# The dt projection recomputed in plain fp32 with its outputs spread over the four 32-partition groups of one PSUM bank, with the matching rstd scaling and token transposes

A Trainium2 kernel in Tile, reviewed for correctness before it was run.

## The reference

~~~python
import jax, jax.numpy as jnp
from jax import lax
import numpy as np
D_MODEL = 1024
BATCH = 1
SEQ = 1024
DEPTH = 1
DEC_BATCH = 8
DEC_SEQ = 8
PAST_LEN = 8192
PAGE_SIZE = 128
D_MIX = D_MODEL
A_HEADS = 4
A_WIDTH = D_MIX // 4
A_HEAD_DIM = A_WIDTH // A_HEADS
CHUNK = 128
B_WIDTH = D_MIX // 4
CONV_B = 3
C_WIDTH = D_MIX // 2
SSM_HEAD_DIM = 64
SSM_HEADS = C_WIDTH // SSM_HEAD_DIM
SSM_GROUPS = 2
SSM_HPG = SSM_HEADS // SSM_GROUPS
D_STATE = 128
CONV_C = 4
SSD_CHUNK = 128
SSM_CONV_DIM = C_WIDTH + 2 * SSM_GROUPS * D_STATE
D_FF = 4 * D_MODEL
EPS = 1e-5
D_IN = 2 * A_WIDTH + 3 * B_WIDTH + C_WIDTH + SSM_CONV_DIM + SSM_HEADS
kernel_name = "hybrid_chunkmlp_shortconv_ssd_decoder_step"
def rmsnorm(x, g):
    xf = x.astype(jnp.float32)
    y = xf * lax.rsqrt(jnp.mean(xf * xf, axis=-1, keepdims=True) + EPS)
    return (y * g.astype(jnp.float32)).astype(x.dtype)
def causal_dwconv(inp, prev, w, b=None):
    K = w.shape[0]
    T = inp.shape[1]
    full = jnp.concatenate([prev.astype(inp.dtype), inp], axis=1)
    out = full[:, 0:T] * w[0]
    for k in range(1, K):
        out = out + full[:, k:k + T] * w[k]
    if b is not None:
        out = out + b
    return out, full[:, T:]
def chunk_mlp(u, v, w_s, b_s):
    bsz, T, _ = u.shape
    n_c = -(-T // CHUNK)
    pad = n_c * CHUNK - T
    vp = jnp.pad(v, ((0, 0), (0, pad), (0, 0))).reshape(bsz, n_c, CHUNK, A_HEADS, A_HEAD_DIM)
    mask = jnp.tril(jnp.ones((CHUNK, CHUNK), dtype=bool))
    wm = jnp.where(mask[None], w_s, jnp.zeros((), w_s.dtype))
    s = jnp.einsum('hts,bcshe->bcthe', wm, vp) + jnp.transpose(b_s)[None, None, :, :, None]
    s = s.reshape(bsz, n_c * CHUNK, A_WIDTH)[:, :T]
    return u * s
def ssd(x, dt, A, Bm, Cm, h0):
    bsz, T = x.shape[0], x.shape[1]
    L = min(SSD_CHUNK, T)
    n_c = -(-T // L)
    pad = n_c * L - T
    padt = lambda a: jnp.pad(a, [(0, 0), (0, pad)] + [(0, 0)] * (a.ndim - 2))
    xs = padt(x).reshape(bsz, n_c, L, SSM_GROUPS, SSM_HPG, SSM_HEAD_DIM)
    dts = padt(dt).reshape(bsz, n_c, L, SSM_GROUPS, SSM_HPG)
    Bs = padt(Bm).reshape(bsz, n_c, L, SSM_GROUPS, D_STATE)
    Cs = padt(Cm).reshape(bsz, n_c, L, SSM_GROUPS, D_STATE)
    a = dts * A.reshape(SSM_GROUPS, SSM_HPG)
    cum = jnp.cumsum(a, axis=2)
    tril = jnp.tril(jnp.ones((L, L), dtype=bool))[None, None, :, :, None, None]
    seg = cum[:, :, :, None] - cum[:, :, None, :]
    decay = jnp.exp(jnp.where(tril, seg, -jnp.inf))
    cb = jnp.einsum('bctgn,bcsgn->bctsg', Cs, Bs)
    wts = cb[..., None] * decay * dts[:, :, None]
    y_diag = jnp.einsum('bctsgk,bcsgkp->bctgkp', wts, xs)
    decay_end = jnp.exp(cum[:, :, -1:] - cum)
    states = jnp.einsum('bcsgn,bcsgk,bcsgkp->bcgkpn', Bs, decay_end * dts, xs)
    chunk_decay = jnp.exp(cum[:, :, -1])
    def step(h, inp):
        st, dec = inp
        return dec[..., None, None] * h + st, h
    h_init = h0.reshape(bsz, SSM_GROUPS, SSM_HPG, SSM_HEAD_DIM, D_STATE)
    h_final, h_starts = lax.scan(step, h_init,
                                 (jnp.moveaxis(states, 1, 0), jnp.moveaxis(chunk_decay, 1, 0)))
    h_starts = jnp.moveaxis(h_starts, 0, 1)
    y_off = jnp.einsum('bctgn,bcgkpn->bctgkp', Cs, h_starts) * jnp.exp(cum)[..., None]
    y = (y_diag + y_off).reshape(bsz, n_c * L, SSM_HEADS, SSM_HEAD_DIM)[:, :T]
    return y, h_final.reshape(bsz, SSM_HEADS, SSM_HEAD_DIM, D_STATE)
def layer(x, conv_prev, sconv_prev, ssm_prev, g1, w_in, w_s, b_s, conv_w, sconv_w, sconv_b,
          dt_bias, a_log, d_skip, ssm_norm, w_out, g2, w_ff1, w_ff2):
    bsz, T, _ = x.shape
    h = rmsnorm(x, g1)
    proj = h @ w_in
    cuts = np.cumsum([A_WIDTH, A_WIDTH, B_WIDTH, B_WIDTH, B_WIDTH, C_WIDTH, SSM_CONV_DIM])
    u, v, bgate, cgate, hb, z, xbc, dt_raw = jnp.split(proj, cuts, axis=-1)
    u = jax.nn.gelu(u, approximate=False)
    v = jax.nn.gelu(v, approximate=False)
    ya = chunk_mlp(u, v, w_s, b_s)
    v_rows = v[:, ((T - 1) // CHUNK) * CHUNK:]
    conv_out, conv_new = causal_dwconv(cgate * hb, conv_prev, conv_w)
    yb = bgate * conv_out
    xbc_c, sconv_new = causal_dwconv(xbc, sconv_prev, sconv_w, sconv_b)
    xbc_c = jax.nn.silu(xbc_c)
    xs, Bm, Cm = jnp.split(xbc_c, [C_WIDTH, C_WIDTH + SSM_GROUPS * D_STATE], axis=-1)
    xs = xs.reshape(bsz, T, SSM_HEADS, SSM_HEAD_DIM).astype(jnp.float32)
    Bm = Bm.reshape(bsz, T, SSM_GROUPS, D_STATE).astype(jnp.float32)
    Cm = Cm.reshape(bsz, T, SSM_GROUPS, D_STATE).astype(jnp.float32)
    dt = jax.nn.softplus(dt_raw.astype(jnp.float32) + dt_bias.astype(jnp.float32))
    A = -jnp.exp(a_log.astype(jnp.float32))
    y, ssm_new = ssd(xs, dt, A, Bm, Cm, ssm_prev.astype(jnp.float32))
    y = y + d_skip.astype(jnp.float32)[:, None] * xs
    y = y.reshape(bsz, T, C_WIDTH).astype(x.dtype)
    yc = rmsnorm(y * jax.nn.silu(z), ssm_norm)
    x = x + jnp.concatenate([ya, yb, yc], axis=-1) @ w_out
    f = jnp.square(jax.nn.relu(rmsnorm(x, g2) @ w_ff1))
    x = x + f @ w_ff2
    return x, v_rows, conv_new, sconv_new, ssm_new.astype(x.dtype)
def trunk(x, conv0, sconv0, ssm0, norm1, w_in, w_s, b_s, conv_w, ssm_conv_w, ssm_conv_b,
          dt_bias, a_log, d_skip, ssm_norm, w_out, norm2, w_ff1, w_ff2, final_norm):
    vs, cs, scs, ss = [], [], [], []
    for l in range(DEPTH):
        x, v_rows, c_new, sc_new, s_new = layer(
            x, conv0[l], sconv0[l], ssm0[l], norm1[l], w_in[l], w_s[l], b_s[l], conv_w[l],
            ssm_conv_w[l], ssm_conv_b[l], dt_bias[l], a_log[l], d_skip[l], ssm_norm[l],
            w_out[l], norm2[l], w_ff1[l], w_ff2[l])
        vs.append(v_rows); cs.append(c_new); scs.append(sc_new); ss.append(s_new)
    y = rmsnorm(x, final_norm)
    return y, jnp.stack(vs), jnp.stack(cs), jnp.stack(scs), jnp.stack(ss)
def setup_inputs(seed: int = 0) -> dict:
    key = jax.random.key(seed)
    ks = jax.random.split(key, 24)
    nrm = lambda k, shape, s: jax.random.normal(k, shape, jnp.float32) * s
    dt0 = jnp.exp(jax.random.uniform(ks[10], (DEPTH, SSM_HEADS), jnp.float32)
                  * (np.log(0.1) - np.log(0.001)) + np.log(0.001))
    return {
        "x_prompt": nrm(ks[0], (BATCH, SEQ, D_MODEL), 1.0),
        "x_sample": nrm(ks[1], (DEC_BATCH, DEC_SEQ, D_MODEL), 1.0),
        "state_conv": nrm(ks[2], (DEPTH, DEC_BATCH, CONV_B - 1, B_WIDTH), 0.5),
        "state_ssm_conv": nrm(ks[3], (DEPTH, DEC_BATCH, CONV_C - 1, SSM_CONV_DIM), 1.0),
        "state_ssm": nrm(ks[4], (DEPTH, DEC_BATCH, SSM_HEADS, SSM_HEAD_DIM, D_STATE), 0.1),
        "norm1": 1.0 + nrm(ks[5], (DEPTH, D_MODEL), 0.02),
        "w_in": nrm(ks[6], (DEPTH, D_MODEL, D_IN), D_MODEL ** -0.5),
        "w_s": nrm(ks[7], (DEPTH, A_HEADS, CHUNK, CHUNK), CHUNK ** -0.5),
        "b_s": nrm(ks[8], (DEPTH, A_HEADS, CHUNK), 0.1),
        "conv_w": nrm(ks[9], (DEPTH, CONV_B, B_WIDTH), CONV_B ** -0.5),
        "ssm_conv_w": nrm(ks[11], (DEPTH, CONV_C, SSM_CONV_DIM), CONV_C ** -0.5),
        "ssm_conv_b": nrm(ks[12], (DEPTH, SSM_CONV_DIM), 0.02),
        "dt_bias": dt0 + jnp.log(-jnp.expm1(-dt0)),
        "a_log": jnp.log(jax.random.uniform(ks[13], (DEPTH, SSM_HEADS), jnp.float32, 1.0, 16.0)),
        "d_skip": 1.0 + nrm(ks[14], (DEPTH, SSM_HEADS), 0.02),
        "ssm_norm": 1.0 + nrm(ks[15], (DEPTH, C_WIDTH), 0.02),
        "w_out": nrm(ks[16], (DEPTH, D_MIX, D_MODEL), D_MIX ** -0.5),
        "norm2": 1.0 + nrm(ks[17], (DEPTH, D_MODEL), 0.02),
        "w_ff1": nrm(ks[18], (DEPTH, D_MODEL, D_FF), D_MODEL ** -0.5),
        "w_ff2": nrm(ks[19], (DEPTH, D_FF, D_MODEL), D_FF ** -0.5),
        "final_norm": 1.0 + nrm(ks[20], (D_MODEL,), 0.02),
    }
def reference(x_prompt, x_sample, state_conv, state_ssm_conv, state_ssm, norm1, w_in, w_s, b_s,
              conv_w, ssm_conv_w, ssm_conv_b, dt_bias, a_log, d_skip, ssm_norm, w_out, norm2,
              w_ff1, w_ff2, final_norm):
    bp = x_prompt.shape[0]
    dtp = x_prompt.dtype
    conv0 = jnp.zeros((DEPTH, bp, CONV_B - 1, B_WIDTH), dtp)
    sconv0 = jnp.zeros((DEPTH, bp, CONV_C - 1, SSM_CONV_DIM), dtp)
    ssm0 = jnp.zeros((DEPTH, bp, SSM_HEADS, SSM_HEAD_DIM, D_STATE), dtp)
    y_prompt, chunk_v_prompt, conv_prompt, ssm_conv_prompt, ssm_prompt = trunk(
        x_prompt, conv0, sconv0, ssm0, norm1, w_in, w_s, b_s, conv_w, ssm_conv_w, ssm_conv_b,
        dt_bias, a_log, d_skip, ssm_norm, w_out, norm2, w_ff1, w_ff2, final_norm)
    y_sample, chunk_v_sample, conv_sample, ssm_conv_sample, ssm_sample = trunk(
        x_sample, state_conv, state_ssm_conv, state_ssm, norm1, w_in, w_s, b_s, conv_w,
        ssm_conv_w, ssm_conv_b, dt_bias, a_log, d_skip, ssm_norm, w_out, norm2, w_ff1, w_ff2,
        final_norm)
    return (y_prompt, y_sample, chunk_v_prompt, conv_prompt, ssm_conv_prompt, ssm_prompt,
            chunk_v_sample, conv_sample, ssm_conv_sample, ssm_sample)
_drawn_inputs = setup_inputs
def setup_inputs(seed=0):
    import zlib
    import numpy as np
    out = dict(_drawn_inputs(seed))
    spreads = {}
    factors = {'d_skip': 5.107, 'ssm_norm': 4.669, 'norm2': 3.635, 'final_norm': 8.776, 'b_s': 5.525}
    for name, (base, spread) in spreads.items():
        noise = np.random.default_rng([zlib.crc32(name.encode()), seed]).standard_normal(out[name].shape)
        drawn = base * np.exp(spread * noise) if base else spread * noise
        out[name] = __import__('jax').numpy.asarray(drawn.astype(out[name].dtype))
    for name, factor in factors.items():
        out[name] = (out[name] * factor).astype(out[name].dtype)
    return out
~~~

## The kernel before

This version passed the check below.

Parts that the change does not touch are left out, as marked.

~~~python
import itertools
from contextlib import ExitStack
import concourse.bass as bass
import concourse.tile as tile
from concourse import mybir
F32 = mybir.dt.float32
F32R = mybir.dt.float32r
BF16 = mybir.dt.bfloat16
AF = mybir.ActivationFunctionType
ALU = mybir.AluOpType
PSUM = bass.MemoryType.PSUM
DRAM = bass.MemoryType.DRAM
P = 128
D = 1024
KT = D // P
SEQ = 1024
NB = 8
NJ = 8
TS = NB * NJ
T = SEQ + TS
L = 128
NC = SEQ // L
H = 8
HD = 64
NF = 32
EPS = 1e-5
CH = ((0, 364), (364, 364), (728, 360))
NH = T // 2
NQ = NH // 2
FB = 4
NFB = NF // FB
# ... lines 32 to 37 left out
NT = 4
NW = NQ // NT
NR = 32
PCOLS = {}
def _layout():
    o = 0
    for name, n in (("g1", 8), ("wdt", 64), ("eps", 1), ("ones", 128), ("dtb", 8), ("alog", 8), ("sconvw", 32),
                    ("sconvb", 8), ("ident", 128), ("tri", 128), ("btri", 64), ("btrid", 64),
                    ("bones", 64), ("bmask", 8), ("mask4", 4), ("cmask", 120), ("eye64", 64), ("eye2", 8), ("sst", 192),
                    ("convw", 6), ("cst", 32), ("dskip", 4), ("g2", 8), ("gf", 8), ("snorm", 4),
                    ("bs", 4), ("bss", 4), ("wst", 512), ("wsst", 256)):
# ... lines 49 to 51 left out
PC = _layout()
PC_A = PCOLS["eps"][0] + 1
PC_B = PCOLS["convw"][0]
PC_W = PCOLS["wst"][0]
HC = (0, 256, 1024)
N_WARM = 8
F_BG, F_CG, F_HB, F_Z, F_XS, F_B, F_C = 4, 6, 8, 10, 14, 18, 20
F_U, F_V = 0, 2
W_IN_ORDER = (F_B, F_B + 1, F_C, F_C + 1, F_XS, F_XS + 1, F_XS + 2, F_XS + 3, F_CG, F_HB, F_BG, F_CG + 1,
              F_HB + 1, F_BG + 1, F_Z, F_Z + 1, F_Z + 2, F_Z + 3, F_V, F_V + 1, F_U, F_U + 1)
def body(nc, tc, I, O):
    ctx = ExitStack()
    V, S, G, PE, SY = nc.vector, nc.scalar, nc.gpsimd, nc.tensor, nc.sync
    const = ctx.enter_context(tc.tile_pool(name="const", bufs=1))
    wstp = ctx.enter_context(tc.tile_pool(name="wstp", bufs=2))
    whlp = ctx.enter_context(tc.tile_pool(name="whlp", bufs=2))
    bigp = ctx.enter_context(tc.tile_pool(name="bigp", bufs=1))
    midp = ctx.enter_context(tc.tile_pool(name="midp", bufs=8))
    statp = ctx.enter_context(tc.tile_pool(name="statp", bufs=1))
    dram = ctx.enter_context(tc.tile_pool(name="dram", bufs=1, space=DRAM))
    cp = const.tile([P, PC_W], F32, name="cp")
    big = bigp.tile([P, KT * 2 * T], F32R, name="big")
# ... lines 74 to 76 left out
    def load_w(src):
        st = wstp.tile([P, 1024], F32, name="wst")
        SY.dma_start(out=st, in_=src)
        return st
    def split_w(st, cuts=(0, 1024), pool=None):
        w = (pool or whlp).tile([P, 2, 1024], F32R, name="whl")
        for a, b in zip(cuts, cuts[1:]):
            S.copy(out=w[:, 0, a:b], in_=st[:, a:b])
            V.tensor_tensor(out=w[:, 1, a:b], in0=st[:, a:b], in1=w[:, 0, a:b].bitcast(F32),
                            op=ALU.subtract)
        return w
    w_plan = [I["w_in"][f] for f in W_IN_ORDER] + [I["w_out"][f] for f in range(KT)] * 2
    w_st, w_sp = {}, {}
    w_pos = [0]
    def w_load(i):
        if i < len(w_plan) and i not in w_st:
            w_st[i] = load_w(w_plan[i])
    def w_split(i):
        if i < len(w_plan) and i not in w_sp:
            w_sp[i] = split_w(w_st[i], HC if i == 0 else (0, 1024))
    def next_w():
# ... lines 98 to 104 left out
        return w_sp[i]
    def mm3(ps, w, k, xt, c0, n, start, stop):
        hi, lo = w[:, 0, k * P:(k + 1) * P], w[:, 1, k * P:(k + 1) * P]
        xh, xl = xt[:, 0, c0:c0 + n], xt[:, 1, c0:c0 + n]
        PE.matmul(ps[:, :n], hi, xh, start=start, stop=False)
        PE.matmul(ps[:, :n], lo, xh, start=False, stop=False)
        PE.matmul(ps[:, :n], hi, xl, start=False, stop=stop)
    def gemm_units(w, xts, ks, evac, hooks=(), first=None):
        for c, (c0, n) in enumerate(CH):
            ps = first if first is not None and c == 0 else gp.tile([P, 512], F32, name="gps", tag="g")
            for i, k in enumerate(ks):
                mm3(ps, w, k, xts[k], c0, n, i == 0, i == len(ks) - 1)
            if c < len(hooks):
                hooks[c]()
            evac(c, ps)
            yield
    def gemm(w, xts, ks, evac, hooks=(), first=None):
        for _ in gemm_units(w, xts, ks, evac, hooks, first):
            pass
    def gemm_k_outer(w, xts, ks, evac):
        pss = [gp.tile([P, 512], F32, name="gps", tag="g") for _ in CH]
        for i, k in enumerate(ks):
            for ps, (c0, n) in zip(pss, CH):
                mm3(ps, w, k, xts[k], c0, n, i == 0, i == len(ks) - 1)
        for c, ps in enumerate(pss):
            evac(c, ps)
    def rms_scale(psums, tp, ttag, ss, dst, nfeat, parts=True):
        if parts:
            hi = tp.tile([P, T], F32R, name="rhi", tag=ttag)
            lo = tp.tile([P, T], F32R, name="rlo", tag=ttag)
            S.copy(out=hi, in_=ss)
            V.tensor_tensor(out=lo, in0=ss, in1=hi.bitcast(F32), op=ALU.subtract)
            for ps, (c0, n) in zip(psums, CH):
                PE.matmul(ps[:, :n], ones, hi[:, c0:c0 + n], start=True, stop=False)
                PE.matmul(ps[:, :n], ones, lo[:, c0:c0 + n], start=False, stop=True)
        v = tp.tile([P, T], F32, name="rv", tag=ttag)
        t = tp.tile([P, T], F32, name="rt", tag=ttag)
        for ps, (c0, n) in zip(psums, CH):
            if not parts:
                PE.matmul(ps[:, :n], C("ones"), ss[:, c0:c0 + n], start=True, stop=True)
            S.activation(out=t[:, c0:c0 + n], in_=ps[:, :n], func=AF.Ln, bias=C("eps"),
                         scale=1.0 / nfeat)
            V.tensor_scalar(out=v[:, c0:c0 + n], in0=ps[:, :n], scalar1=1.0 / nfeat, scalar2=EPS,
                            op0=ALU.mult, op1=ALU.add)
        S.activation(out=dst, in_=t, func=AF.Exp, scale=-0.5)
        for c0, n in CH:
            cs = slice(c0, c0 + n)
            V.tensor_tensor(out=t[:, cs], in0=dst[:, cs], in1=dst[:, cs], op=ALU.mult)
            V.scalar_tensor_tensor(out=t[:, cs], in0=t[:, cs], scalar=-0.5, in1=v[:, cs],
# ... lines 154 to 157 left out
    tmpp = p1.enter_context(tc.tile_pool(name="tmpp", bufs=2))
    cbp = p1.enter_context(tc.tile_pool(name="cbp", bufs=2))
    catp = p1.enter_context(tc.tile_pool(name="catp", bufs=2))
    sml = p1.enter_context(tc.tile_pool(name="sml", bufs=1))
    pps = ExitStack()
    gp = pps.enter_context(tc.tile_pool(name="gp", bufs=3, space=PSUM))
    ap = pps.enter_context(tc.tile_pool(name="ap", bufs=5, space=PSUM))
    ones = const.tile([P, P], F32R, name="onesr")
    def aslots():
        return [ap.tile([P, 512], F32, name="aps", tag="a") for _ in CH]
    ss = statp.tile([P, T], F32, name="ss")
    rstd = statp.tile([P, T], F32, name="rstd")
    wdt = sml.tile([P, KT, 32], F32R, name="wdt")
    wd = C("wdt").rearrange("p (k m) -> p k m", m=8)
    zz = sml.tile([P, KT, 16], F32, name="zz")
    G.memset(zz, 0.0)
    V.tensor_copy(out=wdt[:, :, 16:32], in_=zz)
    warm = tmpp.tile([P, 512], BF16, name="warm", tag="t")
    G.memset(warm, 0.0)
    wps = ap.tile([P, 512], F32, name="aps", tag="a")
    for i in range(N_WARM):
        PE.matmul(wps, warm[:, :P], warm, start=i == 0, stop=i == N_WARM - 1)
    xg = []
    xts = []
    for k in range(KT):
        xt = midp.tile([P, 1112], F32, name="xt", tag="mid")
        xts.append(xt)
        if k == 0:
            SY.dma_start(out=xt[:, :364], in_=I["xT"][k][:, :364])
            S.dma_start(out=cp[:, :PC_A], in_=I["cpack"][:, :PC_A])
            st0 = w_st[0] = wstp.tile([P, 1024], F32, name="wst")
# ... lines 189 to 191 left out
            SY.dma_start(out=xt[:, :T], in_=I["xT"][k])
        if k == 1:
            SY.dma_start(out=st0[:, HC[1]:], in_=w_plan[0][:, HC[1]:])
    w_load(1)
    SY.dma_start(out=cp[:, PC_A:PC_B], in_=I["cpack"][:, PC_A:PC_B])
    SY.dma_start(out=cp[:, PC_B:], in_=I["cpack"][:, PC_B:PC_W])
    def square(k):
        xt = xts[k][:, :T]
        S.activation(out=ss if k == 0 else xt, in_=xt, func=AF.Square)
    def add_square(k):
        if k > 0:
            V.tensor_tensor(out=ss, in0=ss, in1=xts[k][:, :T], op=ALU.add)
    for k in range(KT):
        xt = xts[k]
        b = big[:, k * 2 * T:(k + 1) * 2 * T].rearrange("p (h t) -> p h t", h=2)
        g = C("g1")[:, k:k + 1]
        for a, e in (((0, 364), (364, T)) if k == 0 else ((0, T),)):
            if k > 2:
                S.activation(out=b[:, 0, a:e], in_=xt[:, a:e], func=AF.Identity, scale=g)
            else:
                V.tensor_scalar(out=b[:, 0, a:e], in0=xt[:, a:e], scalar1=g, scalar2=None, op0=ALU.mult)
        if k == 0:
            w_split(0)
        V.scalar_tensor_tensor(out=b[:, 1], in0=xt[:, :T], scalar=g, in1=b[:, 0].bitcast(F32),
                               op0=ALU.mult, op1=ALU.subtract)
        if k == 0:
            V.tensor_copy(out=wdt[:, :, 0:8], in_=wd)
            V.tensor_tensor(out=wdt[:, :, 8:16], in0=wd, in1=wdt[:, :, 0:8].bitcast(F32),
                            op=ALU.subtract)
        if k:
            square(k - 1)
        if k > 2:
            add_square(k - 2)
        xg.append(b)
    w_split(1)
    square(KT - 1)
    add_square(KT - 2)
    add_square(KT - 1)
    def evac_mul(c, ps, dst, rhs=None):
        rhs = rstd if rhs is None else rhs
        c0, n = CH[c]
        V.tensor_tensor(out=dst[:, c0:c0 + n], in0=ps[:, :n], in1=rhs[:, c0:c0 + n], op=ALU.mult)
    def pad_parts(buf, pad, src, c):
        c0, n = CH[c]
        if c < 2:
            return [(buf[:, pad + c0:pad + c0 + n], src[:, :n], lambda a: a[:, c0:c0 + n])]
        m, w = SEQ - c0, NJ + pad
        sb = buf[:, pad + SEQ:pad + SEQ + NB * w].rearrange("p (b w) -> p b w", w=w)
        rows = lambda a: a.rearrange("p (b w) -> p b w", w=NJ)
        return [(buf[:, pad + c0:pad + SEQ], src[:, :m], lambda a: a[:, c0:SEQ]),
                (sb[:, :, pad:], rows(src[:, m:n]), lambda a: rows(a[:, SEQ:T]))]
    def evac_pad(c, ps, buf, pad, rhs=None):
        rhs = rstd if rhs is None else rhs
        for o, i, tok in pad_parts(buf, pad, ps, c):
            V.tensor_tensor(out=o, in0=i, in1=tok(rhs), op=ALU.mult)
    S.copy(out=ones, in_=C("ones"))
    stC = sml.tile([P, 8, 27], F32, name="stC")
    xcS = sml.tile([P, 8, TS], F32, name="xcS")
    mids = {}
    def conv_c(i, buf):
        sb = buf[:, 3 + SEQ:].rearrange("p (b w) -> p b w", w=11)
        G.tensor_copy(out=stC[:, i, 0:3], in_=buf[:, SEQ:SEQ + 3])
        G.tensor_copy(out=stC[:, i, 3:27].rearrange("p (b w) -> p b w", w=3), in_=sb[:, :, 8:11])
        o = midp.tile([P, 1112], F32, name="xc", tag="mid")
# ... lines 256 to 265 left out
    def new_buf(pad, prev):
        w = NJ + pad
        buf = cbp.tile([P, 1115], F32, name="cb", tag="cb")
        G.memset(buf[:, 0:pad], 0.0)
        G.tensor_copy(out=buf[:, pad + SEQ:pad + SEQ + NB * w].rearrange("p (b w) -> p b w", w=w)[:, :, 0:pad],
                      in_=prev.rearrange("p (b w) -> p b w", w=pad))
        return buf
    def proj_c(i, hooks=()):
        buf = new_buf(3, C("sst")[:, i * 24:(i + 1) * 24])
        gemm(next_w(), xg, range(KT), lambda c, ps: evac_pad(c, ps, buf, 3), hooks)
        conv_c(i, buf)
    ps0 = [gp.tile([P, 512], F32, name="gps", tag="g") for _ in CH]
    psd = [ap.tile([P, 512], F32, name="aps", tag="a") for _ in CH]
    w0 = next_w()
    for k in range(KT):
        for h in range(2):
            for ps, (c0, n) in zip(ps0, CH):
                PE.matmul(ps[:, :n], w0[:, 0, k * P:(k + 1) * P], xg[k][:, h, c0:c0 + n],
                          start=k == 0 and h == 0, stop=k == KT - 1 and h == 1)
            if h == 0:
                for ps, (c0, n) in zip(ps0, CH):
                    PE.matmul(ps[:, :n], w0[:, 1, k * P:(k + 1) * P], xg[k][:, 0, c0:c0 + n],
                              start=False, stop=False)
            for ps, (c0, n) in zip(psd, CH):
                PE.matmul(ps[:32, :n], wdt[:, k], xg[k][:, h, c0:c0 + n],
                          start=k == 0 and h == 0, stop=k == KT - 1 and h == 1)
    buf = new_buf(3, C("sst")[:, 4 * 24:5 * 24])
    for c in range(3):
        for o, i, tok in pad_parts(buf, 3, ps0[c], c):
            S.copy(out=o, in_=i)
    dtT = tmpp.tile([P, T], F32, name="dtT", tag="t")[:32]
    for ps, (c0, n) in zip(psd, CH):
        S.copy(out=dtT[:, c0:c0 + n], in_=ps[:32, :n])
    buf5 = new_buf(3, C("sst")[:, 5 * 24:6 * 24])
    gemm(next_w(), xg, range(KT), lambda c, ps: evac_pad(c, ps, buf5, 3),
         first=ap.tile([P, 512], F32, name="aps", tag="a"), hooks=[lambda: rms_scale(aslots(), catp, "yb", ss, rstd, D, False)])
    for c in range(3):
        for o, i, tok in pad_parts(buf, 3, ps0[c], c):
            V.tensor_tensor(out=o, in0=o, in1=tok(rstd), op=ALU.mult)
    conv_c(4, buf)
    V.tensor_tensor(out=dtT, in0=dtT, in1=rstd[:32], op=ALU.mult)
    conv_c(5, buf5)
    xb = sml.tile([P, 9, 8], F32, name="xb")
    ee = sml.tile([P, 9, 8], F32, name="ee")
    e2 = sml.tile([P, 9, 8], F32, name="e2")
    s2 = sml.tile([P, 9, 8], F32, name="s2")
    dt = sml.tile([P, 9, 8], F32, name="dt")
    av = sml.tile([P, 9, 8], F32, name="av")
    na = sml.tile([P, 8], F32, name="na")
    dpv = []
    def dt_tokens(cs):
        if not dpv:
            dps = ap.tile([P, 512], F32, name="aps", tag="a")
            dpv.append(dps[:, :72].rearrange("p (c h) -> p c h", h=8))
        for c in cs:
            if c < NC:
                PE.matmul(dpv[0][:, c], dtT[:, c * L:(c + 1) * L], C("eye2")[:32], start=True, stop=True)
            else:
                PE.matmul(dpv[0][:TS, NC], dtT[:, SEQ:T], C("eye2")[:32], start=True, stop=True)
    def softplus():
        dt_tokens((6, 7, 8))
        G.memset(xb, 0.0)
        bias8 = C("dtb").unsqueeze(1).broadcast_to([P, NC, 8])
        V.tensor_tensor(out=xb[:, 0:NC], in0=dpv[0][:, 0:NC], in1=bias8, op=ALU.add)
        V.tensor_tensor(out=xb[:TS, NC], in0=dpv[0][:TS, NC], in1=C("dtb")[:TS], op=ALU.add)
        S.activation(out=ee, in_=xb, func=AF.Abs)
        S.activation(out=ee, in_=ee, func=AF.Exp, scale=-1.0)
        V.tensor_scalar(out=e2, in0=ee, scalar1=2.0, scalar2=None, op0=ALU.add)
        V.reciprocal(out=e2, in_=e2)
        V.tensor_tensor(out=ee, in0=ee, in1=e2, op=ALU.mult)
        V.tensor_tensor(out=s2, in0=ee, in1=ee, op=ALU.mult)
# ... lines 337 to 343 left out
        V.tensor_scalar(out=na, in0=na, scalar1=-1.0, scalar2=None, op0=ALU.mult)
        V.tensor_tensor(out=av, in0=dt, in1=na.unsqueeze(1).broadcast_to([P, 9, 8]), op=ALU.mult)
    asm = sml.tile([TS, NB, 8], F32, name="asm")
    cum = sml.tile([P, 64], F32, name="cum")
    cumS = sml.tile([P, 8], F32, name="cumS")
    cumT = sml.tile([64, L], F32, name="cumT")
    cumTS = sml.tile([8, TS], F32, name="cumTS")
    scr = dram.tile([64, L], F32, name="scr")
    scrS = dram.tile([8, TS], F32, name="scrS")
    ecum = sml.tile([P, 64], F32, name="ecum")
    ecumS = sml.tile([P, 8], F32, name="ecumS")
    cd = sml.tile([P, 64], F32, name="cd")
    cdS = sml.tile([P, NB, 8], F32, name="cdS")
    dend = sml.tile([P, 64], F32, name="dend")
    dendS = sml.tile([TS, 8], F32, name="dendS")
    def cumsums():
        aP = av[:, 0:NC].rearrange("p c h -> p (c h)")
        aS = av[:TS, NC]
        V.tensor_tensor(out=asm, in0=aS.unsqueeze(1).broadcast_to([TS, NB, 8]),
                        in1=C("bmask")[:TS].unsqueeze(2).broadcast_to([TS, NB, 8]), op=ALU.mult)
        cps = ap.tile([P, 512], F32, name="aps", tag="a")
        PE.matmul(cps[:, 0:64], C("tri"), aP, start=True, stop=True)
        PE.matmul(cps[:, 64:128], C("ones"), aP, start=True, stop=True)
        PE.matmul(cps[:, 128:192], C("ones")[:TS], asm.rearrange("p b h -> p (b h)"), start=True, stop=True)
        o = PCOLS["btri"][0]
        PE.matmul(cps[:, 192:200], cp[:TS, o:o + 2 * TS], aS, start=True, stop=True)
        PE.matmul(cps[:TS, 200:208], C("bones")[:TS], aS, start=True, stop=True)
        PE.matmul(cps[:64, 256:384], aP, C("tri"), start=True, stop=True)
        PE.matmul(cps[:8, 384:448], aS, C("btri")[:TS], start=True, stop=True)
        V.tensor_copy(out=cumT, in_=cps[:64, 256:384])
        V.tensor_copy(out=cumTS, in_=cps[:8, 384:448])
# ... lines 375 to 377 left out
        SY.dma_start(out=scrS, in_=cumTS)
        V.tensor_tensor(out=dend, in0=cps[:, 64:128], in1=cum, op=ALU.subtract)
        V.tensor_tensor(out=dendS, in0=cps[:TS, 200:208], in1=cumS[:TS], op=ALU.subtract)
        S.activation(out=dend, in_=dend, func=AF.Exp)
        S.activation(out=dendS, in_=dendS, func=AF.Exp)
# ... lines 383 to 389 left out
    stB = sml.tile([P, 2, 18], F32, name="stB")
    catB = []
    V.tensor_tensor(out=ss, in0=rstd, in1=rstd, op=ALU.mult)
    def proj_b(i):
        cg = tmpp.tile([P, T], F32, name="cg", tag="t")
        yield from gemm_units(next_w(), xg, range(KT),
                              lambda c, ps: evac_mul(c, ps, cg, ss))
        buf = new_buf(2, C("cst")[:, i * 16:(i + 1) * 16])
        yield from gemm_units(next_w(), xg, range(KT),
                              lambda c, ps: evac_pad(c, ps, buf, 2, cg))
        sb = buf[:, 2 + SEQ:2 + SEQ + 80].rearrange("p (b w) -> p b w", w=10)
        G.tensor_copy(out=stB[:, i, 0:2], in_=buf[:, SEQ:SEQ + 2])
        G.tensor_copy(out=stB[:, i, 2:18].rearrange("p (b w) -> p b w", w=2), in_=sb[:, :, 8:10])
        y = catp.tile([P, T], F32, name="yb", tag="yb")
        yield from gemm_units(next_w(), xg, range(KT),
                              lambda c, ps: evac_mul(c, ps, y))
        cv = cbp.tile([P, 1115], F32, name="cv", tag="cb")
        w = C("convw")[:, i * 3:i * 3 + 3]
        W = 1104
        S.activation(out=cv[:, :W], in_=buf[:, 0:W], func=AF.Identity, scale=w[:, 0:1])
        for k in range(1, 3):
            V.scalar_tensor_tensor(out=cv[:, :W], in0=buf[:, k:k + W], scalar=w[:, k:k + 1],
                                   in1=cv[:, :W], op0=ALU.mult, op1=ALU.add)
        V.tensor_tensor(out=y[:, :SEQ], in0=y[:, :SEQ], in1=cv[:, :SEQ], op=ALU.mult)
        V.tensor_tensor(out=y[:, SEQ:].rearrange("p (b w) -> p b w", w=NJ),
                        in0=y[:, SEQ:].rearrange("p (b w) -> p b w", w=NJ),
                        in1=cv[:, SEQ:SEQ + 80].rearrange("p (b w) -> p b w", w=10)[:, :, 2:10],
                        op=ALU.mult)
        catB.append(y)
    p2 = ExitStack()
    ssd = p2.enter_context(tc.tile_pool(name="ssd", bufs=2))
    hT = ssd.tile([P, 512], F32, name="hT", bufs=1)
    ident = C("ident")
    def hp(a):
        return a.rearrange("p (h e) -> p h e", e=HD)
    def bc(a, n):
        return a.unsqueeze(2).broadcast_to([a.shape[0], a.shape[1], n])
    def ssd_front(n, xsrc, bsrc, csrc, dtc, dendc, cumc, dec, mask):
        xps = ap.tile([P, 512], F32, name="aps", tag="a")
        for i in range(4):
            PE.transpose(xps[:n, i * P:(i + 1) * P], xsrc(i), ident)
        bps = ap.tile([P, 512], F32, name="aps", tag="a")
        for g in range(2):
            PE.transpose(bps[:n, g * P:(g + 1) * P], bsrc(g), ident)
            PE.matmul(bps[:n, 256 + g * n:256 + (g + 1) * n], bsrc(g), csrc(g), start=True, stop=True)
        xdt = ssd.tile([P, 512], F32, name="xdt", tag="xdt")
        V.tensor_tensor(out=hp(xdt)[:n], in0=hp(xps)[:n], in1=bc(dtc, HD), op=ALU.mult)
        xw = ssd.tile([P, 512], F32, name="xw", tag="xw")
        V.tensor_tensor(out=hp(xw)[:n], in0=hp(xdt)[:n], in1=bc(dendc, HD), op=ALU.mult)
        bt = ssd.tile([P, 256], F32, name="bt", tag="bt")
        S.copy(out=bt[:n], in_=bps[:n, 0:256])
        cbm = ssd.tile([P, 2 * L], F32, name="cbm", tag="cbm")
        V.tensor_tensor(out=cbm[:n, :2 * n].rearrange("p (g t) -> p g t", t=n),
                        in0=bps[:n, 256:256 + 2 * n].rearrange("p (g t) -> p g t", t=n),
                        in1=mask.unsqueeze(1).broadcast_to([n, 2, n]), op=ALU.mult)
        for h in range(H):
            S.activation(out=dec[:, h], in_=dec[:, h], func=AF.Relu, scale=-1.0, bias=cumc[:, h:h + 1])
        S.activation(out=dec, in_=dec, func=AF.Exp, scale=-1.0)
        for g in range(2):
            V.tensor_tensor(out=dec[:, 4 * g:4 * g + 4], in0=dec[:, 4 * g:4 * g + 4],
                            in1=cbm[:n, g * n:(g + 1) * n].unsqueeze(1).broadcast_to([n, 4, n]),
                            op=ALU.mult)
        return xw, bt, dec, xdt
    def ssd_y(n, dec, xdt):
        yps = ap.tile([P, 512], F32, name="aps", tag="a")
        for h in range(H):
            PE.matmul(yps[:n, h * HD:(h + 1) * HD], dec[:, h], xdt[:n, h * HD:(h + 1) * HD],
                      start=True, stop=True)
        return yps
    def ssd_back(n, yt, xsrc, dst):
        tps = ap.tile([P, 512], F32, name="aps", tag="a")
        for i in range(4):
            if n == P:
                PE.transpose(tps[:, i * n:(i + 1) * n], yt[:, i * P:(i + 1) * P], ident)
            else:
                PE.matmul(tps[:, i * n:(i + 1) * n], yt[:, i * P:(i + 1) * P], C("eye64"), start=True, stop=True)
        for i in range(4):
            V.scalar_tensor_tensor(out=dst(i), in0=xsrc(i), scalar=C("dskip")[:, i:i + 1],
                                   in1=tps[:, i * n:(i + 1) * n], op0=ALU.mult, op1=ALU.add)
    def stages_chunk(c):
        tk = slice(c * L, (c + 1) * L)
        hs = slice(c * 8, (c + 1) * 8)
        st = {}
        def front():
            dec = ssd.tile([P, 8, L], F32, name="dec", tag="dec")
# ... lines 475 to 479 left out
        def middle():
            xw, bt, dec, xdt = st["f"]
            yps = ssd_y(L, dec, xdt)
            yt = ssd.tile([P, 512], F32, name="yt", tag="yt")
            if c == 0:
                S.copy(out=yt, in_=yps)
            else:
                ops = ap.tile([P, 512], F32, name="aps", tag="a")
                for g in range(2):
                    PE.matmul(ops[:, g * 256:(g + 1) * 256], mids[6 + g][:, tk],
                              hT[:, g * 256:(g + 1) * 256], start=True, stop=True)
                V.tensor_tensor(out=hp(yt), in0=hp(ops), in1=bc(ecum[:, hs], HD), op=ALU.mult)
                V.tensor_tensor(out=yt, in0=yt, in1=yps, op=ALU.add)
            sps = ap.tile([P, 512], F32, name="aps", tag="a")
            for g in range(2):
                PE.matmul(sps[:, g * 256:(g + 1) * 256], bt[:, g * P:(g + 1) * P],
                          xw[:, g * 256:(g + 1) * 256], start=True, stop=True)
            if c == 0:
                S.copy(out=hT, in_=sps)
            else:
                V.tensor_tensor(out=hp(hT), in0=hp(hT), in1=bc(cd[:, hs], HD), op=ALU.mult)
                V.tensor_tensor(out=hT, in0=hT, in1=sps, op=ALU.add)
            if c == NC - 1:
                S.dma_start(out=O["ssm_p"], in_=hT)
            st["y"] = yt
# ... lines 505 to 507 left out
    def stages_sample():
        st = {}
        def front():
            dec = ssd.tile([P, 8, L], F32, name="dec", tag="dec")[:TS, :, :TS]
            SY.dma_start(out=dec, in_=scrS.rearrange("h t -> (h t)").partition_broadcast(TS).rearrange(
                "p (h t) -> p h t", t=TS))
            xw, bt, _, xdt = ssd_front(TS, lambda i: xcS[:, i], lambda g: xcS[:, 4 + g],
                                       lambda g: xcS[:, 6 + g], dt[:TS, NC], dendS, cumS[:TS], dec,
                                       C("btri")[:TS])
            yps = ssd_y(TS, dec, xdt)
            yt = ssd.tile([TS, 512], F32, name="ytS", bufs=1)
            S.copy(out=yt, in_=yps[:TS])
            bx = ssd.tile([P, 2, 768], F32R, name="bx", bufs=1)
            for src, n, tag, div, o in ((bt, 256, "xw", 1, 0), (xw, 512, "hh", 2, 256)):
                hl = ssd.tile([P, 2, n], F32R, name="hl", tag=tag, bufs=2 if tag == "xw" else 1)[:TS]
                S.copy(out=hl[:, 0], in_=src[:TS])
                V.tensor_tensor(out=hl[:, 1], in0=src[:TS], in1=hl[:, 0].bitcast(F32), op=ALU.subtract)
                for q in range(2):
                    for i in range(4):
# ... lines 527 to 529 left out
            ch = ssd.tile([P, 2, 2, TS], F32R, name="ch", bufs=1)
            S.copy(out=ch[:, :, 0], in_=c32)
            V.tensor_tensor(out=ch[:, :, 1], in0=c32, in1=ch[:, :, 0].bitcast(F32), op=ALU.subtract)
            st.update(bx=bx, ch=ch, yt=yt)
        def batch(b):
            def run():
                if b == 0:
                    st["o"] = ap.tile([P, 512], F32, name="aps", tag="a")
                ops = st["o"]
                h0 = ssd.tile([P, 512], F32, name="h0", tag="h0", bufs=2)
                SY.dma_start(out=h0, in_=I["h0"][b])
                hh = ssd.tile([P, 2, 512], F32R, name="hh", tag="hh", bufs=1)
                S.copy(out=hh[:, 0], in_=h0)
                G.tensor_tensor(out=hh[:, 1], in0=h0, in1=hh[:, 0].bitcast(F32), op=ALU.subtract)
                cm = ssd.tile([P, 2, 2 * TS], F32R, name="cm", tag="cm")
                m = C("cmask")[:, TS - NJ * (b + 1):2 * TS - NJ * (b + 1)]
                G.tensor_tensor(out=cm.rearrange("p g (h t) -> p (g h) t", t=TS),
                                in0=st["ch"].rearrange("p g h t -> p (g h) t").bitcast(F32),
                                in1=m.unsqueeze(1).broadcast_to([P, 4, TS]), op=ALU.mult)
                for g in range(2):
                    e = slice(g * 256, (g + 1) * 256)
                    PE.matmul(ops[:, e], cm[:, g], hh[:, 0, e], start=b == 0 and g == 0, stop=False,
                              skip_group_check=True)
                    PE.matmul(ops[:TS, e], cm[:, g, :TS], hh[:, 1, e], start=False,
                              stop=b == NB - 1 and g == 1, skip_group_check=True)
                q = b // 4
                bm = ssd.tile([P, 256], F32R, name="bm", tag="bm")
                V.tensor_scalar(out=bm, in0=st["bx"][:, q, :256].bitcast(F32), scalar1=C("mask4")[:, b % 4:b % 4 + 1],
                                scalar2=None, op0=ALU.mult)
                sps = ap.tile([P, 512], F32, name="aps", tag="a")
                for g in range(2):
                    PE.matmul(sps[:, g * 256:(g + 1) * 256], bm[:, g * P:(g + 1) * P],
                              st["bx"][:, q, 256 + g * 256:512 + g * 256], start=True, stop=True)
                V.tensor_tensor(out=hp(h0), in0=hp(h0), in1=bc(cdS[:, b], HD), op=ALU.mult)
                V.tensor_tensor(out=h0, in0=h0, in1=sps, op=ALU.add)
                S.dma_start(out=O["ssm_s"][b], in_=h0)
            return run
        def back():
            yo = ssd.tile([P, 512], F32, name="yo", tag="yt")
            V.tensor_tensor(out=hp(yo), in0=hp(st["o"]), in1=bc(ecumS, HD), op=ALU.mult)
            V.tensor_tensor(out=yo[:TS], in0=yo[:TS], in1=st["yt"], op=ALU.add)
            ssd_back(TS, yo, lambda i: xcS[:, i], lambda i: mids[i][:, SEQ:T])
        return [front] + [batch(b) for b in range(NB)] + [back]
    cs = [stages_chunk(c) for c in range(NC)]
    sm = stages_sample()
    order = [sm[0], cs[0][0], cs[1][0]]
    for c in range(NC):
        order.append(cs[c][1])
        if c:
            order.append(cs[c - 1][2])
        order.append(sm[c + 1])
        if c + 2 < NC:
            order.append(cs[c + 2][0])
    order += [cs[NC - 1][2], sm[-1]]
    zs = []
    def proj_z(i):
        z = tmpp.tile([P, T], F32, name="z", tag="t")
# ... lines 587 to 590 left out
    def gate(i):
# ... lines 592 to 595 left out
        else:
            sq = tmpp.tile([P, T], F32, name="sq", tag="t")
# ... lines 598 to 619 left out
    am = p3.enter_context(tc.tile_pool(name="am", bufs=1))
    rstc = am.tile([P, T], F32, name="rstc")
# ... lines 622 to 627 left out
    cw = am.tile([P, PC - PC_W], F32, name="cw")
    SY.dma_start(out=cw, in_=I["cpack"][:, PC_W:])
    wm = am.tile([P, 4, L], F32, name="wm")
    V.tensor_tensor(out=wm, in0=cw[:, :4 * L].rearrange("p (h t) -> p h t", t=L),
                    in1=C("tri").unsqueeze(1).broadcast_to([P, 4, L]), op=ALU.mult)
    wms = am.tile([TS, 4, TS], F32, name="wms")
    V.tensor_tensor(out=wms, in0=cw[:TS, 4 * L:].rearrange("p (h t) -> p h t", t=TS),
                    in1=C("btri")[:TS].unsqueeze(1).broadcast_to([TS, 4, TS]), op=ALU.mult)
    vt = am.tile([P, NC, 256], F32, name="vt")
    vts = am.tile([TS, 256], F32, name="vts")
    sT = am.tile([P, NC, 256], F32, name="sT")
    sTs = am.tile([TS, 256], F32, name="sTs")
    vs = []
    def proj_v(i, hooks):
        v = midp.tile([P, 1112], F32, name="v", tag="mid")
# ... lines 643 to 645 left out
    def turn(i):
        v = vs[i]
        for q in range(2):
            tps = ap.tile([P, 512], F32, name="aps", tag="a")
# ... lines 650 to 653 left out
        tps = ap.tile([P, 512], F32, name="aps", tag="a")
        PE.transpose(tps[:TS, :P], v[:, SEQ:T], ident)
        S.copy(out=vts[:, i * P:(i + 1) * P], in_=tps[:TS, :P])
    def mix(i):
        for hh in range(2):
            h = 2 * i + hh
            es = slice(h * HD, (h + 1) * HD)
            mps = ap.tile([P, 512], F32, name="aps", tag="a")
# ... lines 662 to 665 left out
            mps = ap.tile([P, 512], F32, name="aps", tag="a")
# ... lines 667 to 680 left out
    for i in range(2):
        u = midp.tile([P, 1112], F32, name="u", tag="mid")
# ... lines 683 to 693 left out
        for q in range(2):
            tps = ap.tile([P, 512], F32, name="aps", tag="a")
# ... lines 696 to 699 left out
        tps = ap.tile([P, 512], F32, name="aps", tag="a")
# ... lines 701 to 708 left out
    qp = p4.enter_context(tc.tile_pool(name="qp", bufs=12))
    wrp = p4.enter_context(tc.tile_pool(name="wrp", bufs=5))
    wh2 = p4.enter_context(tc.tile_pool(name="wh2", bufs=1))
    sm = p4.enter_context(tc.tile_pool(name="sm", bufs=1))
    xcd = dram.tile([7, P, 4 * 2 * NH], F32, name="xcd")
    def qtile(name, dtype=F32):
        return qp.tile([P, T], dtype, name=name, tag="q")
    S.activation(out=rstd[:, 0:1], in_=C("ones")[:, 0:1], func=AF.Sqrt)
    x1 = []
    def load_x1(f):
        xr = midp.tile([P, 1112], F32, name="x1", tag="mid")
# ... lines 720 to 724 left out
    def proj_out(t, f):
# ... lines 726 to 728 left out
        pss = [gp.tile([P, 512], F32, name="gps", tag="g") for _ in range(2)]
# ... lines 730 to 741 left out
        else:
            sq = qtile("sq")[:, :NH]
            S.activation(out=sq, in_=xr, func=AF.Square)
            V.tensor_tensor(out=s, in0=s, in1=sq, op=ALU.add)
    def token_sums(ps, parts, n):
        for h, a in enumerate(parts):
            for j in range(n):
# ... lines 749 to 752 left out
    def token_rsqrt(ps, n):
        r = sm.tile([NW, 2 * NT], F32, name="rcr", tag="rcr", bufs=3)[:, :n]
# ... lines 755 to 762 left out
        return r
    def rsqrt_tokens(ps, parts, n):
        token_sums(ps, parts, n)
        return token_rsqrt(ps, n)
# ... lines 767 to 772 left out
    CQ = (slice(0, NQ), slice(NQ, NH))
# ... lines 774 to 789 left out
    XS = 4 * 2 * NH
# ... lines 791 to 817 left out
    XSEQ = ORDER0 + ORDER1[2:] + ORDER1 * (NFB - 3) + LAST_ORDER1
# ... lines 819 to 822 left out
    QS = {"11": 0, "12": 1, "21": 2, "22": 3}
    LAST2 = 14 * NFB - 7
    WSEQ = [0, 1, 14, 15, *range(2, 14), *range(16, 14 * NFB)]
# ... lines 826 to 833 left out
    def load_q(hb, q):
        if hb < 2 * NFB:
            pool, tag = (wrp, "wr") if q in ("11", "21") or hb == 0 else (wstp, "wst")
            t = raw[hb, q] = pool.tile([P, 1024], F32, name="wq", tag=tag)
            SY.dma_start(out=t, in_=I["w1" if hb % 2 == 0 else "w2"][hb // 2, QS[q]])
    def wsums(hb):
# ... lines 840 to 842 left out
        s1 = raw[hb, "s1"] = wrp.tile([P, 1024], F32, name="ws", tag="wr")
# ... lines 844 to 893 left out
    for f in range(KT):
# ... lines 895 to 898 left out
        if f == 0:
            r0 = rsqrt_tokens(ap.tile([P, 512], F32, name="aps", tag="a"), [ss[:, :NH]], 2 * NT)
        elif f == 1:
            for c in range(2):
                ps = ap.tile([P, 512], F32, name="aps", tag="a")
# ... lines 904 to 913 left out
    ppb = p4.enter_context(tc.tile_pool(name="ppb", bufs=2, space=PSUM))
    ppa_stack = ExitStack()
    ppa = ppa_stack.enter_context(tc.tile_pool(name="ppa", bufs=2, space=PSUM))
    turns = itertools.cycle((ppa, ppb))
    def bank(pool=None):
        return (pool or next(turns)).tile([P, 2, 512], F32, name="ps", tag="ps")
    acc = []
    early, early_q = {}, []
    for q in ("11", "12"):
        early_q.append(wstp.tile([P, 1024], F32, name="wq", tag="wst"))
# ... lines 924 to 939 left out
    def ff1(i):
# ... lines 941 to 1055 left out
        return f
    def row(a, t, m, cs=slice(0, NH)):
        return x1[4 * a + m][:, t * NH + cs.start:t * NH + cs.stop]
    def u2(m):
# ... lines 1060 to 1081 left out
    INTO = {1: (0, 0, ALU.add), 7: (1, 1, ALU.subtract), 4: (1, 0, ALU.subtract), 2: (0, 0, ALU.add),
# ... lines 1083 to 1127 left out
    def ff2_last(f):
# ... lines 1129 to 1152 left out
        ET = mybir.EngineType
        with tc.manual_schedule(engines={ET.PE, ET.DVE, ET.Activation, ET.Pool}):
            last_products(fo, put)
    def last_products(fo, put):
# ... lines 1157 to 1168 left out
        pq = p4.enter_context(tc.tile_pool(name="pq", bufs=4, space=PSUM))
        def one():
            return pq.tile([P, 512], F32, name="p1", tag="pc")
# ... lines 1172 to 1227 left out
    HALF = {0: slice(0, NH), 2: slice(NH, NH + NQ), 3: slice(NH + NQ, T)}
# ... lines 1229 to 1291 left out
_OUTS = {
# ... lines 1293 to 1295 left out
def _pack(np, v):
# ... lines 1297 to 1320 left out
    put("mask4", np.tile(blk[:32, :32:NJ], (4, 1)))
    put("cmask", np.kron(np.arange(15) == 7, np.ones((P, NJ), f)))
    put("eye64", np.tile(np.eye(TS, dtype=f), (2, 1)))
# ... lines 1324 to 1332 left out
    put("bss", np.tile(v["b_s"][0][:, :NJ].T, (NB, 1)), TS)
# ... lines 1334 to 1340 left out
def kernel(**inputs):
# ... lines 1342 to 1362 left out
    I = {k: nc.dram_tensor(k, a.shape, F32, kind="ExternalInput").ap() for k, a in ins.items()}
    O = {k: nc.dram_tensor(k, s, F32, kind="ExternalOutput").ap() for k, s in _OUTS.items()}
# ... lines 1365 to 1384 left out
~~~

## The change

The dt projection drops its float32r hi/lo products and uses fp32 weights with `g1` folded in, applied straight to the raw `xts[k]` tiles as they arrive. Each quarter of the prompt tokens goes to its own 32-partition group of a single PSUM bank, so four narrow products use different column groups of the array and two fewer PSUM banks are held. The rstd scaling then runs per partition group, and `dt_tokens` selects each group with a slice of the identity to bring tokens onto partitions.

~~~diff
--- before.py
+++ after.py
@@ -166,13 +166,10 @@
     def aslots():
         return [ap.tile([P, 512], F32, name="aps", tag="a") for _ in CH]
     ss = statp.tile([P, T], F32, name="ss")
     rstd = statp.tile([P, T], F32, name="rstd")
-    wdt = sml.tile([P, KT, 32], F32R, name="wdt")
-    wd = C("wdt").rearrange("p (k m) -> p k m", m=8)
-    zz = sml.tile([P, KT, 16], F32, name="zz")
-    G.memset(zz, 0.0)
-    V.tensor_copy(out=wdt[:, :, 16:32], in_=zz)
+    wdt = sml.tile([P, KT, 32], F32, name="wdt")
+    G.memset(wdt, 0.0)
     warm = tmpp.tile([P, 512], BF16, name="warm", tag="t")
     G.memset(warm, 0.0)
     wps = ap.tile([P, 512], F32, name="aps", tag="a")
     for i in range(N_WARM):
@@ -200,10 +197,20 @@
         S.activation(out=ss if k == 0 else xt, in_=xt, func=AF.Square)
     def add_square(k):
         if k > 0:
             V.tensor_tensor(out=ss, in0=ss, in1=xts[k][:, :T], op=ALU.add)
+    V.tensor_tensor(out=wdt[:, :, 0:8], in0=C("wdt").rearrange("p (k m) -> p k m", m=8),
+                    in1=C("g1").unsqueeze(2).broadcast_to([P, KT, 8]), op=ALU.mult)
+    psd = ap.tile([P, 512], F32, name="aps", tag="a")
+    DTQ = SEQ // 4
+    def dt_products(k):
+        parts = [(j, 0, DTQ, j * DTQ) for j in range(4)] + [(j, DTQ, 32, SEQ + 32 * j) for j in range(2)]
+        for j, o, n, t in parts:
+            PE.matmul(psd[32 * j:32 * j + 32, o:o + n], wdt[:, k], xts[k][:, t:t + n],
+                      start=k == 0 and o == 0, stop=k == KT - 1, skip_group_check=True)
     for k in range(KT):
         xt = xts[k]
+        dt_products(k)
         b = big[:, k * 2 * T:(k + 1) * 2 * T].rearrange("p (h t) -> p h t", h=2)
         g = C("g1")[:, k:k + 1]
         for a, e in (((0, 364), (364, T)) if k == 0 else ((0, T),)):
             if k > 2:
@@ -213,12 +220,8 @@
         if k == 0:
             w_split(0)
         V.scalar_tensor_tensor(out=b[:, 1], in0=xt[:, :T], scalar=g, in1=b[:, 0].bitcast(F32),
                                op0=ALU.mult, op1=ALU.subtract)
-        if k == 0:
-            V.tensor_copy(out=wdt[:, :, 0:8], in_=wd)
-            V.tensor_tensor(out=wdt[:, :, 8:16], in0=wd, in1=wdt[:, :, 0:8].bitcast(F32),
-                            op=ALU.subtract)
         if k:
             square(k - 1)
         if k > 2:
             add_square(k - 2)
@@ -274,9 +277,8 @@
         buf = new_buf(3, C("sst")[:, i * 24:(i + 1) * 24])
         gemm(next_w(), xg, range(KT), lambda c, ps: evac_pad(c, ps, buf, 3), hooks)
         conv_c(i, buf)
     ps0 = [gp.tile([P, 512], F32, name="gps", tag="g") for _ in CH]
-    psd = [ap.tile([P, 512], F32, name="aps", tag="a") for _ in CH]
     w0 = next_w()
     for k in range(KT):
         for h in range(2):
             for ps, (c0, n) in zip(ps0, CH):
@@ -285,26 +287,28 @@
             if h == 0:
                 for ps, (c0, n) in zip(ps0, CH):
                     PE.matmul(ps[:, :n], w0[:, 1, k * P:(k + 1) * P], xg[k][:, 0, c0:c0 + n],
                               start=False, stop=False)
-            for ps, (c0, n) in zip(psd, CH):
-                PE.matmul(ps[:32, :n], wdt[:, k], xg[k][:, h, c0:c0 + n],
-                          start=k == 0 and h == 0, stop=k == KT - 1 and h == 1)
     buf = new_buf(3, C("sst")[:, 4 * 24:5 * 24])
     for c in range(3):
         for o, i, tok in pad_parts(buf, 3, ps0[c], c):
             S.copy(out=o, in_=i)
-    dtT = tmpp.tile([P, T], F32, name="dtT", tag="t")[:32]
-    for ps, (c0, n) in zip(psd, CH):
-        S.copy(out=dtT[:, c0:c0 + n], in_=ps[:32, :n])
+    dtT = tmpp.tile([P, T], F32, name="dtT", tag="t")[:, :DTQ + 32]
+    S.copy(out=dtT[:, :DTQ], in_=psd[:, :DTQ])
+    S.copy(out=dtT[:64, DTQ:], in_=psd[:64, DTQ:DTQ + 32])
     buf5 = new_buf(3, C("sst")[:, 5 * 24:6 * 24])
     gemm(next_w(), xg, range(KT), lambda c, ps: evac_pad(c, ps, buf5, 3),
          first=ap.tile([P, 512], F32, name="aps", tag="a"), hooks=[lambda: rms_scale(aslots(), catp, "yb", ss, rstd, D, False)])
     for c in range(3):
         for o, i, tok in pad_parts(buf, 3, ps0[c], c):
             V.tensor_tensor(out=o, in0=o, in1=tok(rstd), op=ALU.mult)
     conv_c(4, buf)
-    V.tensor_tensor(out=dtT, in0=dtT, in1=rstd[:32], op=ALU.mult)
+    for j in range(4):
+        r = slice(32 * j, 32 * j + 32)
+        V.tensor_tensor(out=dtT[r, :DTQ], in0=dtT[r, :DTQ], in1=rstd[r, j * DTQ:(j + 1) * DTQ], op=ALU.mult)
+        if j < 2:
+            V.tensor_tensor(out=dtT[r, DTQ:], in0=dtT[r, DTQ:], in1=rstd[r, SEQ + 32 * j:SEQ + 32 * j + 32],
+                            op=ALU.mult)
     conv_c(5, buf5)
     xb = sml.tile([P, 9, 8], F32, name="xb")
     ee = sml.tile([P, 9, 8], F32, name="ee")
     e2 = sml.tile([P, 9, 8], F32, name="e2")
@@ -318,11 +322,15 @@
             dps = ap.tile([P, 512], F32, name="aps", tag="a")
             dpv.append(dps[:, :72].rearrange("p (c h) -> p c h", h=8))
         for c in cs:
             if c < NC:
-                PE.matmul(dpv[0][:, c], dtT[:, c * L:(c + 1) * L], C("eye2")[:32], start=True, stop=True)
+                o = 32 * (c // 2)
+                PE.matmul(dpv[0][:, c], dtT[:, c % 2 * L:(c % 2 + 1) * L], C("ident")[:, o:o + 8],
+                          start=True, stop=True)
             else:
-                PE.matmul(dpv[0][:TS, NC], dtT[:, SEQ:T], C("eye2")[:32], start=True, stop=True)
+                for j in range(2):
+                    o = 32 * j
+                    PE.matmul(dpv[0][o:o + 32, NC], dtT[:64, DTQ:], C("ident")[:64, o:o + 8], start=True, stop=True)
     def softplus():
         dt_tokens((6, 7, 8))
         G.memset(xb, 0.0)
         bias8 = C("dtb").unsqueeze(1).broadcast_to([P, NC, 8])
~~~

## The check

The check is the build for the chip, then a run in the instruction-level simulator with its race detector on. The run must end, and the outputs must be finite and agree with the reference within bounds. The ways it can end:

A. it passes
B. a data race: two accesses to the same memory (SBUF, PSUM or DRAM) that nothing orders, a PSUM bank conflict among them
C. a semaphore race: a wait that different increments can meet, or an increment or clear that is not ordered with a wait and can change what the wait sees
D. deadlock or hang: instructions wait on each other for ever, whether the build finds the cycle, the simulator stops, or the run times out
E. NaN or inf turns up in an output or on the way
F. wrong values: finite, but they differ from the reference by more than the check allows
G. a read of memory that was never written or still holds another tile's data, or an access out of bounds
H. the build refuses the kernel: no space, an operand or instruction that the hardware rules do not allow, or a check of the builder such as low-precision accumulation
I. the chip stops the program with an error

## The review, before the run

**PSUM accumulation in `psd` (highest risk).** One bank holds six regions: quadrants 0–3 at columns 0:256, and quadrants 0–1 at columns 256:288. The flag is `start=k == 0 and o == 0`, so the two tail regions never get a start of their own.
- `parts` lists the four `o == 0` products first. At k = 0 the start on quadrant j therefore clears the bits of the whole 2 KiB bank in that quadrant before `(j, 256)` arrives.
- The tail product finds clear bits and overwrites, so no NaN is added. For k = 1..7 both regions accumulate.
- The Trainium skill's "PSUM — Partial Sum Buffer" limits the clear to the quadrants written. The start on quadrant 1 therefore leaves quadrant 0's bits alone.
- `batch(b)` in the passing version already depends on a bank-wide clear over columns, with `start=b == 0 and g == 0` and `skip_group_check=True`.
- Tile serialises same-bank accesses within a tensor, so the order holds.

**Column tiles.** Outputs start at partitions 0, 32, 64 and 96 with M = 32 and K = 128. The skill page "TensorE: Matmul & The Clock Gate" allows those four starts. The same skill's PSUM page says float32r matmuls force the full column group; the operands here are plain F32 on both sides (`wdt`, `xts[k]`). All products use row position 0, so no two row tiles meet in one bank.

**`xts[k]` overwritten in place.** `square(k)` writes `xt` for k > 0. It is called as `square(k - 1)` in trip k, after `dt_products(k - 1)` in trip k−1, and `square(KT - 1)` follows the loop. The new PE read precedes the write in code, so it becomes a tracked WAR. PE needs nothing from `square` for these products, so there is no cycle.

**`wdt`.** `G.memset(wdt, 0.0)` precedes the Vector write of columns 0:8, a tracked WAW. `g1` and `wdt` occupy pack columns 0:72 and `PC_A` is 73, so the DMA already traced supplies both. The `[P, 8, 8]` shapes agree. Folding `g1[:, k]` into the weight matches the old scaling of x.

**`dtT` coverage.** `S.copy` fills all 128 rows of 0:256, and rows 0:64 of 256:288. Rows 64:128 of the tail stay unwritten. The only tail readers are the `j < 2` multiplies (rows 0:64) and `dtT[:64, DTQ:]`. Rows 8–31 of each quadrant are true zeros from the weights, so contracting over 128 rows with the identity adds no NaN.

**Index check.** For chunk c, `o = 32 * (c // 2)`. The product gives `dtT[o + n, (c % 2) * 128 + m]`, which is token 256·(c//2) + 128·(c%2) + m = 128c + m, head n. For c = 5 that is quadrant 2, columns 128:256, tokens 640–767, which is right. Sample products put token 1024 + 32j + m on partition 32j + m, so rows 0:64 of slot `NC` are filled as `softplus` reads them.

**rstd.** The all-ones matmul makes every partition of `rstd` equal. Slices `j * DTQ` and `SEQ + 32 * j` match the token split. Both inputs start in the same quadrant.

**Slots.** `ap` has 5 banks. The opening sequence is `wps`, `psd`, `first`, then three `aslots()`, against `wps` plus three `psd` tiles plus `first` before, so pressure falls. `sml` loses `zz`. `tmpp` keeps `warm` then `dtT` on tag `t`.

**Leftover names.** `wd` and `zz` have no visible reader left. `psd` as a list is gone from both loops, and `eye2` is merely unused.

**Engine collisions.** ACT reads `psd` after all PE writes, and Vector reads `dps` after `dt_tokens`. Both are tracked by tile.

**Numerics.** fp32 by fp32 replaces a hi/lo sum, with one extra rounding in `wdt * g1`.

The place that deserves least trust is `psd[32 * j:32 * j + 32, o:o + n]` with its partial starts. It needs quadrant-wise clearing and an accepted fp32 column tile at partition 96.

Chances: A 88, B 1.5, C 0.5, D 1, E 1, F 3, G 1, H 3.5, I 0.5.

Forecast: A

## The result

The version passed the check. It also gave the right result on a Trainium2 chip.

## An earlier try

An earlier version of this change gave wrong values:

~~~text
output 0 (1, 1024, 1024): relative error 1.796e-01 (under 2e-2 is asked for); farthest at (0, 196, 596): 5.928909778594971 for -18.642711639404297
output 1 (8, 8, 1024): relative error 2.215e-01 (under 2e-2 is asked for); farthest at (2, 1, 829): -13.09351634979248 for 16.378732681274414
output 2 (1, 1, 128, 256): relative error 3.600e-07 (under 2e-2 is asked for); farthest at (0, 0, 35, 223): 1.2204264402389526 for 1.2204246520996094
output 3 (1, 1, 2, 256): relative error 4.443e-07 (under 2e-2 is asked for); farthest at (0, 0, 1, 216): -4.647071361541748 for -4.647068023681641
output 4 (1, 1, 3, 1024): relative error 3.409e-07 (under 2e-2 is asked for); farthest at (0, 0, 1, 725): -2.115710973739624 for -2.1157126426696777
output 5 (1, 1, 8, 64, 128): relative error 1.317e+00 (under 2e-2 is asked for); farthest at (0, 0, 5, 56, 32): 0.11252003908157349 for 1.8028687238693237
output 6 (1, 8, 8, 256): relative error 3.621e-07 (under 2e-2 is asked for); farthest at (0, 0, 2, 162): 2.1211588382720947 for 2.12115740776062
output 7 (1, 8, 2, 256): relative error 4.730e-07 (under 2e-2 is asked for); farthest at (0, 1, 1, 170): 7.162017345428467 for 7.162020206451416
[cut]
~~~

From that version to this one:

~~~diff
--- before.py
+++ after.py
@@ -203,18 +203,19 @@
     psd = ap.tile([P, 512], F32, name="aps", tag="a")
     DTQ = SEQ // 4
     def dt_products(k):
         parts = [(j, 0, DTQ, j * DTQ) for j in range(4)] + [(j, DTQ, 32, SEQ + 32 * j) for j in range(2)]
         for j, o, n, t in parts:
             PE.matmul(psd[32 * j:32 * j + 32, o:o + n], wdt[:, k], xts[k][:, t:t + n],
                       start=k == 0 and o == 0, stop=k == KT - 1, skip_group_check=True)
     for k in range(KT):
         xt = xts[k]
+        dt_products(k)
         b = big[:, k * 2 * T:(k + 1) * 2 * T].rearrange("p (h t) -> p h t", h=2)
         g = C("g1")[:, k:k + 1]
         for a, e in (((0, 364), (364, T)) if k == 0 else ((0, T),)):
             if k > 2:
                 S.activation(out=b[:, 0, a:e], in_=xt[:, a:e], func=AF.Identity, scale=g)
             else:
                 V.tensor_scalar(out=b[:, 0, a:e], in0=xt[:, a:e], scalar1=g, scalar2=None, op0=ALU.mult)
         if k == 0:
             w_split(0)
@@ -273,19 +274,18 @@
                       in_=prev.rearrange("p (b w) -> p b w", w=pad))
         return buf
     def proj_c(i, hooks=()):
         buf = new_buf(3, C("sst")[:, i * 24:(i + 1) * 24])
         gemm(next_w(), xg, range(KT), lambda c, ps: evac_pad(c, ps, buf, 3), hooks)
         conv_c(i, buf)
     ps0 = [gp.tile([P, 512], F32, name="gps", tag="g") for _ in CH]
     w0 = next_w()
     for k in range(KT):
-        dt_products(k)
         for h in range(2):
             for ps, (c0, n) in zip(ps0, CH):
                 PE.matmul(ps[:, :n], w0[:, 0, k * P:(k + 1) * P], xg[k][:, h, c0:c0 + n],
                           start=k == 0 and h == 0, stop=k == KT - 1 and h == 1)
             if h == 0:
                 for ps, (c0, n) in zip(ps0, CH):
                     PE.matmul(ps[:, :n], w0[:, 1, k * P:(k + 1) * P], xg[k][:, 0, c0:c0 + n],
                               start=False, stop=False)
     buf = new_buf(3, C("sst")[:, 4 * 24:5 * 24])
~~~

## Which parts matter

Each of these was run through the same check:

- the change without its part at lines 170 to 174 (from `wdt = sml.tile([P, KT, 32], F32R, name="wdt")`) of the kernel before: was refused by the build ("AssertionError: matmul: lhsT has dtype dt.float32r and rhs dt.float32; when either input is float32 or float32r both must have the same dtype (the compiler back end fails NEFF generation with NCC_IBIR034 "Mixing of 32-bit and non-32-bit Matmult inputs not supported"); tensor_copy one operand into a tile of the other's dtype /   line 1377, in kernel: body(nc, tc, I, O) /   line 215, in body: dt_products(k)")
- the change without its part at lines 306 to 324 (from `V.tensor_tensor(out=dtT, in0=dtT, in1=rstd[:32], op=ALU.mult)`) of the kernel before: was refused by the build ("AssertionError: tensor_tensor partition size mismatch: AP[0] has 128 partitions, AP[2] has 32 partitions /   line 1365, in kernel: body(nc, tc, I, O) /   line 305, in body: V.tensor_tensor(out=dtT, in0=dtT, in1=rstd[:32], op=ALU.mult)")

## Why

**The in-place square decides it.** The old dt products read `xg[k]`, slices of `big` that the squares never touch. The new ones read `xts[k]`, and `square(k)` writes its result back into that tile: `out=ss if k == 0 else xt`. Only `xts[0]` survives unchanged.

In this version `dt_products(k)` sits at the top of trip k. `square(k)` is traced in trip k+1 as `square(k - 1)`, or as `square(KT - 1)` after the loop. Each matmul therefore precedes the write in code, and Tile makes the square wait for the read.

The earlier try had the same call in the later loop over `w0`, after every square. Tile then ordered the matmuls behind the squares. That is a well-ordered program, but for k = 1 to 7 its matmuls read x².

The printed errors fit. Outputs 2, 3, 4, 6 and 7 (chunk v rows and convolution states) do not depend on dt and agree to about 4e-7. Output 5, the prompt SSM state, is off by 1.317, and outputs 0 and 1 by about 0.2. The diff between the two versions moves that one line only, so it accounts for the failure. The tool text is cut after output 7.

**Six regions in one bank.** The flag is `start=k == 0 and o == 0`. `parts` lists the four products at columns 0:256 before the two tails at 256:288. Each start clears its own quadrant's bits across the whole bank, so the tail at k = 0 overwrites, and k = 1 to 7 add.
- With `start=k == 0` on the tails too, they would clear the bits of columns 0:256. In quadrants 0 and 1 the products at k = 1 would then overwrite those columns and lose the k = 0 term (not run).

The Trainium skill's page "PSUM — Partial Sum Buffer" gives the clear as bank by written quadrant. That is why the start in quadrant 1 does not harm quadrant 0.

**Unwritten bytes.** `dtT[:64, DTQ:]` is filled only for 64 partitions. The tail multiplies stop at `j < 2`, and the sample transposes read `dtT[:64, DTQ:]`. A 128-row contraction there would have read unwritten memory (not run). Rows 8 to 31 of each quadrant hold real zeros, because `G.memset(wdt, 0.0)` fills the unused weight columns.

**Token order.** Chunk c is read from quadrant `c // 2`, columns `c % 2 * L`, and selected by `C("ident")[:, o:o + 8]` with o = 32·(c // 2). This gives token 256·(c // 2) + 128·(c % 2) + m = 128c + m. Rstd uses the same split.

**Runs with a part left out.** Without the new `wdt` block, the build refused float32r weights against float32 `xts`. Without the new rstd and transpose block, it refused a 128-against-32 partition mismatch. These show that the parts must go together. They say nothing about values.

**Not settled.** No run isolates the start flags, the order of `parts` or the tail row limit. Those rest on the skill and on the pass.

## On a chip

The version also gave the right result on a Trainium2 chip, so correctness is not left to the simulator alone, although how many runs were made is not shown. Whether the narrow products actually overlap in the array and save time is shown by nothing above.

## The review in hindsight

The review forecast A and was right.

The step that matters most is its paragraph on `xts[k]`: "`square(k)` writes `xt` for k > 0. It is called as `square(k - 1)` in trip k, after `dt_products(k - 1)` in trip k−1, and `square(KT - 1)` follows the loop." That is exactly the order the earlier try lacked. The review checked both the ordinary trips and the last square after the loop, and so closed the one fault that a run above shows to be real.

Its work on the PSUM flags, on the unwritten tail rows and on the token index (c = 5 giving tokens 640–767) agrees with the code and with the pass.

One weakness is in the ranking. It gave least trust to the partial starts in `psd`. It rightly rested the overwrite on the read preceding the write in code. The tracking keeps whatever order the code states for that read and write. What protects the values is where the `dt_products(k)` call stands, and the review could have said that moving the call below the squares would give wrong numbers without any race.

## What to carry to other kernels

When a change makes a matmul read a rawer tile than before, list every later in-place write to that tile and place the new read ahead of it in code. Tile orders such a tracked read and write of one tile as the code states, so a read placed too late is not a race: as the earlier try shows, it gives finite wrong values. Outputs that still agree to a few 1e-7 help narrow down which computation went bad.
